# A change to a kernel

A Trainium2 kernel in Tile for eight cores. Each change is traced through the code before it is run; then its result is given, and at the end why.

## The inputs

From the reference program:

~~~python
D_MODEL = 2048
BATCH = 1
SEQ = 256
DEPTH = 1
D_A = D_MODEL // 2
D_B = D_MODEL // 2
D_C = D_MODEL // 2
GROUP = 128
N_GROUPS_B = D_B // GROUP
CHUNK = 128
CONV_A = 3
CONV_C = 31
N_BRANCH = 3
D_FF = -(-8 * D_MODEL // (3 * 256)) * 256
LN_EPS = 1e-5
DEEPNORM_ALPHA = (2 * DEPTH) ** 0.25
DEEPNORM_BETA = (8 * DEPTH) ** -0.25
D_IN = 3 * D_A + 2 * D_B + 2 * D_C + N_BRANCH * D_MODEL
SPLITS = (D_A, 2 * D_A, 3 * D_A, 3 * D_A + D_B, 3 * D_A + 2 * D_B,
          3 * D_A + 2 * D_B + D_C, 3 * D_A + 2 * D_B + 2 * D_C)
kernel_name = "hybrid_gated_conv_sgu_conformer_deepnorm"
_first_inputs = setup_float32
_narrow_inputs = setup_float32
~~~

The reference program's inputs, by name, type and shape, before any split over the cores:

~~~text
x: bfloat16 [1, 256, 2048]
ln_in_g: bfloat16 [2048]
ln_in_b: bfloat16 [2048]
w_in: bfloat16 [1, 2048, 13312]
gate_bias: bfloat16 [1, 6144]
conv_a_w: bfloat16 [1, 3, 1024]
sg_ln_g: bfloat16 [1, 1024]
sg_ln_b: bfloat16 [1, 1024]
sg_w: bfloat16 [1, 8, 128, 128]
sg_b: bfloat16 [1, 8, 128]
cc_conv_w: bfloat16 [1, 31, 1024]
cc_conv_b: bfloat16 [1, 1024]
cc_ln_g: bfloat16 [1, 1024]
cc_ln_b: bfloat16 [1, 1024]
w_branch: bfloat16 [1, 3, 1024, 2048]
w_out: bfloat16 [1, 2048, 2048]
ln_mix_g: bfloat16 [1, 2048]
ln_mix_b: bfloat16 [1, 2048]
w_ffn_in: bfloat16 [1, 2048, 11264]
w_ffn_out: bfloat16 [1, 5632, 2048]
ln_ffn_g: bfloat16 [1, 2048]
ln_ffn_b: bfloat16 [1, 2048]
~~~

## The kernel

This version passes the check below.

~~~python
import concourse.bass as bass
import concourse.tile as tile
from concourse import mybir
from concourse.replica_groups import get_hbm_peer
BF = mybir.dt.bfloat16
F32 = mybir.dt.float32
I32 = mybir.dt.int32
ALU = mybir.AluOpType
ACTF = mybir.ActivationFunctionType
ALPHA = 2.0 ** 0.25
EPS = 1e-5
W8 = ("core_a", "core_b", "hbm")
KB = 16
DEPTH = 3
NT = 23
def input_shard_spec():
    return {
        "x": (None, W8, None),
        "conv_a_w": (None, None, W8),
        "sg_ln_g": (None, W8),
        "sg_ln_b": (None, W8),
        "sg_w": (None, W8, None, None),
        "sg_b": (None, W8, None),
        "cc_conv_w": (None, None, W8),
        "cc_conv_b": (None, W8),
        "cc_ln_g": (None, W8),
        "cc_ln_b": (None, W8),
        "w_branch": (None, None, None, W8),
        "w_out": (None, None, W8),
        "ln_mix_g": (None, W8),
        "ln_mix_b": (None, W8),
        "w_ffn_out": (None, None, W8),
        "ln_ffn_g": (None, W8),
        "ln_ffn_b": (None, W8),
    }
def kernel(tc, ins, outs):
    nc = tc.nc
    out = outs[0]
    from contextlib import ExitStack
    with ExitStack() as es:
        P1 = es.enter_context(tc.sbuf_pool(name="p1", bufs=1))
        PW = es.enter_context(tc.sbuf_pool(name="pw", bufs=1))
        PT = es.enter_context(tc.sbuf_pool(name="pt", bufs=2))
        PS = es.enter_context(tc.psum_pool(name="ps", bufs=6))
        PX = es.enter_context(tc.psum_pool(name="px", bufs=2))
        pid_sp = nc.sync.partition_id()
        pid_dve = nc.vector.partition_id()
        pid_act = nc.scalar.partition_id()
        par_sp = pid_sp % 2
        par_dve = pid_dve % 2
        par_pe = nc.tensor.partition_id() % 2
        xn_all = P1.tile([128, 2, 8, 8, 32], BF, name="xn_all")
        stv_all = P1.tile([128, 8, 12], F32, name="stv_all")
        stc_all = P1.tile([128, 8, 12], F32, name="stc_all")
        yall = [P1.tile([128, 8, 256], BF, name=f"yall{n}") for n in range(3)]
        mall = [[P1.tile([128, 8, 128], BF, name=f"mall{h}{j}") for j in range(2)] for h in range(2)]
        st1_all = [P1.tile([128, 8, 6], F32, name=f"st1_{h}") for h in range(2)]
        x1all = [[P1.tile([128, 8, 128], BF, name=f"x1all{h}{j}") for j in range(2)] for h in range(2)]
        aall = [[P1.tile([128, 8, 2, 128], BF, name=f"aall{h}{c}")[:] for c in range(3 - 2 * h)] for h in range(2)]
        xn_flat = xn_all[:].rearrange("p c r k t -> p (c r k t)")
        for c in range(2):
            aall[1].insert(
                c, xn_flat[:, 2048 * c:2048 * c + 2048].rearrange("p (r i t) -> p r i t", r=8, i=2)
            )
        st2_all = [P1.tile([128, 8, 6 * (h + 1)], F32, name=f"st2_{h}") for h in range(2)]
        oall = yall
        zrecv = {nm: P1.tile([128, 256], BF, name=f"zr_{nm}") for nm in ("cg", "ca", "bv", "ac", "ah", "ab", "bu")}
        shared = [
            *zrecv.values(),
            xn_all, stv_all, stc_all, *yall, *mall[0], *mall[1], *st1_all, *x1all[0], *x1all[1], *aall[0], aall[1][2], *st2_all
        ]
        cc = es.enter_context(
            tc.collective(replica_groups=[list(range(8))], shared_outs=[t[:] for t in shared], sems=36)
        )
        es.enter_context(tc.manual_schedule())
        sem_i = [0]
        def gather(dst, src, join=None):
            if join is None:
                s = cc.sems[sem_i[0]]
                sem_i[0] += 1
                state = [s, 0, []]
            else:
                state = join.state
            state[1] += cc.remote_dma_broadcast_einops(dst, src, remote_sem=state[0], repeat="R p f -> S p R f")
            state[2].append(dst)
            def wait():
                if state[2]:
                    cc.wait_inc(state[0], state[1], acquire=state[2])
                    state[2] = []
            wait.state = state
            return wait
        def to_pair(dst, src):
            s = cc.sems[sem_i[0]]
            sem_i[0] += 1
            for arm in tc.SwitchCoreId([mybir.EngineType.Pool], n=128):
                peer = get_hbm_peer(arm.pa)
                mask = peer.peer_dma_mask
                cc.remote_dma(
                    dst, src, remote_sem=s, pid=peer.peer_pid, routing_id=peer.peer_routing_id, dma_engine_mask=mask
                )
            cc.wait_inc(s, mask.bit_count(), acquire=[dst])
        ones = P1.tile([128, 128], BF, name="ones")
        nc.vector.memset(ones[:], 1.0)
        epst = P1.tile([128, 1], F32, name="epst")
        nc.vector.memset(epst[:], EPS)
        tabs = P1.tile([128, 1], F32, name="tabs")
        def table(func):
            nc.scalar.activation(tabs[:], ones[:, 0:1], func)
        table(ACTF.Sqrt)
        xs = P1.tile([128, 512], BF, name="xs")
        nc.sync.dma_start(out=xs[:], in_=ins["x"][0].rearrange("t (q d) -> q t d", q=4))
        scr = [P1.tile([128, 256], F32, name=f"scr{i}") for i in range(2)]
        gb4 = [t[0:4, :].bitcast(BF) for t in scr]
        for t, nm in zip(gb4, ("ln_in_g", "ln_in_b")):
            nc.scalar.dma_start(out=t, in_=ins[nm].rearrange("(q d) -> q d", q=4))
        rowsB = P1.tile([49, 128], BF, name="rowsB")
        nc.scalar.dma_start(
            out=rowsB[0:6, :],
            in_=ins["gate_bias"][0].rearrange("(n r j p) -> r n j p", n=3, r=8, j=2)[bass.ds(pid_act, 1)].rearrange(
                "r n j p -> (r n) j p"
            ),
        )
        nc.scalar.dma_start(out=rowsB[6:9, :], in_=ins["conv_a_w"][0])
        nc.scalar.dma_start(out=rowsB[9:40, :], in_=ins["cc_conv_w"][0])
        ident = P1.tile([128, 128], BF, name="ident")
        nc.gpsimd.memset(ident[:], 1.0)
        nc.gpsimd.affine_select(
            out=ident[:], in_=ident[:], pattern=[[-1, 128]], compare_op=ALU.is_equal, fill=0.0, base=0,
            channel_multiplier=1,
        )
        sel = P1.tile([4, 128], BF, name="sel")
        nc.gpsimd.memset(sel[:], 1.0)
        for sign, base in ((1, 0), (-1, 31)):
            nc.gpsimd.affine_select(
                out=sel[:], in_=sel[:], pattern=[[sign, 128]], compare_op=ALU.is_ge, fill=0.0, base=base,
                channel_multiplier=-32 * sign,
            )
        o = 40
        for nm in ("cc_conv_b", "cc_ln_g", "cc_ln_b", "sg_ln_g", "sg_ln_b"):
            nc.gpsimd.dma_start(out=rowsB[o:o + 1, :], in_=ins[nm][0:1, :])
            o += 1
        for nm in ("ln_mix_g", "ln_mix_b"):
            nc.gpsimd.dma_start(out=rowsB[o:o + 2, :], in_=ins[nm][0].rearrange("(j p) -> j p", p=128))
            o += 2
        C_GB, C_CA, C_CC = 0, 6, 9
        C_CB, C_CG, C_CBB, C_SG, C_SB, C_MG, C_MB = 40, 41, 42, 43, 44, 45, 47
        warm_src = P1.tile([128, 512], BF, name="warm_src")
        nc.vector.memset(warm_src[:], 0.0)
        ypad = P1.tile([128, 286], BF, name="ypad")
        nc.vector.memset(ypad[:, 0:30], 0.0)
        chpad = P1.tile([128, 258], F32, name="chpad")
        nc.vector.memset(chpad[:, 0:2], 0.0)
        ao = [P1.tile([128, 6, 128], BF, name=f"ao{h}") for h in range(2)]
        flags = P1.tile([128, 3], F32, name="flags")
        nc.vector.memset(flags[:], 1.0)
        nc.vector.memset(flags[:, 1:2], 0.0)
        masks = P1.tile([128, 2], F32, name="masks")
        for i in range(2):
            nc.vector.tensor_copy(masks[:, i:i + 1], flags[:, bass.ds(par_dve + i, 1)])
        even, odd = masks[:, 0:1], masks[:, 1:2]
        tsum = [mall[1][h][:, 0:4, :] for h in range(2)]
        comb = P1.tile([128, 4, 32], F32, name="comb")
        c32 = P1.tile([128, 32], F32, name="c32")
        nc.vector.tensor_reduce(
            out=c32[:], in_=ident[:].rearrange("p (b t) -> p t b", b=4), axis=mybir.AxisListType.X, op=ALU.add
        )
        nc.vector.tensor_scalar(
            comb[:], c32[:].unsqueeze(1).to_broadcast([128, 4, 32]), 0.25, None, op0=ALU.mult
        )
        def warm(n):
            p = PS.tile([128, 512], F32, tag="mm", name="warm")
            for i in range(n):
                nc.tensor.matmul(p[:], warm_src[:, 0:128], warm_src[:], start=i == 0, stop=i == n - 1)
        wq = []
        depth = [DEPTH]
        def order_after(d, a):
            tc.add_manual_dep(
                d.ins, a.ins.name,
                mybir.DependencyInfo(mybir.DependencyClass.Sync, mybir.DependencyReason.DATA), reason="pace",
            )
        def wload(out_, in_, after=None):
            d = nc.sync.dma_start(out=out_, in_=in_)
            deps = [after] if after is not None else []
            if len(wq) >= depth[0]:
                deps.append(wq[-depth[0]])
            for a in deps:
                order_after(d, a)
            wq.append(d)
        win = ins["w_in"][0].rearrange("(k p) e -> p k e", p=128)
        wy = {}
        def load_y(name, sec, parts=((0, 4), (4, 8)), after=None):
            if parts[0][0] == 0:
                wy[name] = PW.tile([128, 8, 256], BF, tag="w4", bufs=7, name=f"wy_{name}")
            t = wy[name]
            for a, b in parts:
                wload(
                    t[:, a:b, :],
                    win[:, bass.ds(par_sp * 8 + a, b - a), bass.ds((pid_sp // 2) * 256 + sec * 1024, 256)],
                    after,
                )
        wg = {}
        def load_g(n):
            t = PW.tile([128, KB, 256], BF, tag="wg", bufs=3, name=f"wg{n}")
            for hf in range(4):
                ks = slice(4 * hf, 4 * hf + 4)
                wload(t[:, ks, :], win[:, ks, bass.ds(pid_sp * 256 + 7168 + n * 2048, 256)])
            wg[n] = t
        load_y("cg", 6)
        load_y("ca", 5)
        load_y("bv", 4, ((0, 4), (4, 6)))
        def newton(var, n, neg=False):
            nq = PT.tile([128, 5, 2], F32, tag="nq", bufs=4, name="nq")
            v, y, a, y1, r = (nq[:, i, 0:n] for i in range(5))
            if neg:
                nc.vector.tensor_scalar(v, var, -1.0, EPS, op0=ALU.mult, op1=ALU.add)
            else:
                nc.vector.tensor_scalar(v, var, EPS, None, op0=ALU.add)
            yield
            nc.vector.tensor_scalar(
                y.bitcast(I32), v.bitcast(I32), -0.5, 1597463007.0, op0=ALU.mult, op1=ALU.add
            )
            yield
            def vyy(y_):
                if n == 1:
                    nc.vector.scalar_tensor_tensor(out=a, in0=v, scalar=y_, in1=y_, op0=ALU.mult, op1=ALU.mult)
                    yield
                else:
                    nc.vector.tensor_tensor(out=a, in0=v, in1=y_, op=ALU.mult)
                    yield
                    nc.vector.tensor_tensor(out=a, in0=a, in1=y_, op=ALU.mult)
                    yield
            yield from vyy(y)
            nc.vector.scalar_tensor_tensor(out=y1, in0=a, scalar=-3.0, in1=y, op0=ALU.add, op1=ALU.mult)
            yield
            yield from vyy(y1)
            nc.vector.tensor_scalar(a, a, 0.0625, -0.75, op0=ALU.mult, op1=ALU.add)
            yield
            nc.vector.tensor_tensor(out=r, in0=a, in1=y1, op=ALU.mult)
            return r
        def rstd_act(var, scale=1.0, n=1):
            t = PT.tile([128, 2, 2], F32, tag="rs", name="rs")
            nc.scalar.activation(t[:, 0, 0:n], var, ACTF.Sqrt, bias=epst[:], scale=scale)
            yield
            nc.vector.reciprocal(out=t[:, 1, 0:n], in_=t[:, 0, 0:n])
            return t[:, 1, 0:n]
        def drain(gen, fill=()):
            fill = list(fill)
            while True:
                try:
                    next(gen)
                except StopIteration as e:
                    for f in fill:
                        f()
                    return e.value
                if fill:
                    fill.pop(0)()
        st = P1.tile([128, 6], F32, name="st")
        nc.vector.bn_stats(out=st[:], in_=xs[:])
        mv = P1.tile([128, 2], F32, name="mv")
        nc.vector.bn_aggr(out=mv[:], in_=st[:])
        nc.vector.scalar_tensor_tensor(
            out=mv[:, 1:2], in0=mv[:, 0:1], scalar=mv[:, 0:1], in1=mv[:, 1:2], op0=ALU.mult, op1=ALU.add
        )
        warm(6)
        grow, brow = (PS.tile([128, 512], F32, tag="mm", name=nm) for nm in ("grow", "brow"))
        nc.tensor.matmul(grow[:], sel[:], gb4[0], start=True, stop=True)
        ps = PX.tile([128, 2], F32, tag="px", name="ps_st")
        nc.tensor.matmul(ps[:], comb[:].rearrange("p b t -> p (b t)"), mv[:], start=True, stop=True)
        nc.tensor.matmul(brow[:], sel[:], gb4[1], start=True, stop=True)
        mv2 = P1.tile([128, 3], F32, name="mv2")
        nc.vector.tensor_copy(mv2[:, 0:2], ps[:])
        nc.vector.scalar_tensor_tensor(
            out=mv2[:, 2:3], in0=mv2[:, 0:1], scalar=mv2[:, 0:1], in1=mv2[:, 1:2], op0=ALU.mult, op1=ALU.subtract
        )
        xg = P1.tile([128, 512], F32, name="xg")
        xh = P1.tile([128, 512], BF, name="xh")
        def xg_half(c):
            cs = slice(256 * c, 256 * c + 256)
            def f():
                nc.vector.scalar_tensor_tensor(
                    out=xg[:, cs], in0=xs[:, cs], scalar=mv2[:, 0:1], in1=grow[:, cs], op0=ALU.subtract, op1=ALU.mult
                )
            return f
        rstd_gen = rstd_act(mv2[:, 2:3], -1.0)
        next(rstd_gen)
        for c in range(2):
            xg_half(c)()
        rstd = drain(rstd_gen)
        xnT = [P1.tile([128, 8, 32], BF, name=f"xnT{c}") for c in range(2)]
        xw = []
        warm(3)
        for c in range(2):
            cs = slice(256 * c, 256 * c + 256)
            nc.vector.scalar_tensor_tensor(
                out=xh[:, cs], in0=xg[:, cs], scalar=rstd, in1=brow[:, cs], op0=ALU.mult, op1=ALU.add
            )
            psx = PX.tile([128, 2, 4, 32], BF, tag="px", name="psx")
            for j in range(2):
                nc.tensor.transpose(
                    psx[:, j].rearrange("p q t -> p (q t)"), xh[:, (2 * c + j) * 128:(2 * c + j + 1) * 128], ident[:]
                )
            dst = xnT[c][:].rearrange("p (q j) t -> p j q t", q=4)
            if c == 0:
                cp = nc.scalar.copy(dst, psx[:])
            else:
                cp = nc.vector.tensor_copy(dst, psx[:])
            xw.append(
                gather(xn_all[:, c].rearrange("p r k t -> p r (k t)"), xnT[c][:].rearrange("p k t -> p (k t)"))
            )
        table(ACTF.Sigmoid)
        sgw = P1.tile([128, 128], BF, name="sgw")
        bs1 = P1.tile([1, 128], BF, name="bs1")
        nc.gpsimd.dma_start(out=sgw[:], in_=ins["sg_w"][0, 0])
        nc.gpsimd.dma_start(out=bs1[:], in_=ins["sg_b"][0, 0:1, :])
        depth[0] = DEPTH + 1
        load_y("bv", 4, ((6, 8),), cp)
        load_y("ac", 1)
        load_y("ah", 2)
        load_y("ab", 0)
        load_y("bu", 3)
        load_g(0)
        load_g(1)
        load_g(2)
        wb = {}
        for n in (2, 0, 1):
            t = PW.tile([128, 8, 256], BF, tag="w4", bufs=7, name=f"wb{n}")
            for hf in range(2):
                ks = slice(4 * hf, 4 * hf + 4)
                wload(t[:, ks], ins["w_branch"][0, n].rearrange("(k p) e -> p k e", p=128)[:, ks])
            wb[n] = t
        depth[0] = DEPTH
        wo = []
        for hf in range(2):
            t = PW.tile([128, 8, 256], BF, tag="w4", bufs=7, name=f"wo{hf}")
            for kk in (0, 4):
                wload(
                    t[:, kk:kk + 4],
                    ins["w_out"][0, hf * 1024 + kk * 128:hf * 1024 + kk * 128 + 512].rearrange("(k p) e -> p k e", p=128),
                )
            wo.append(t)
        wfi = ins["w_ffn_in"][0].rearrange("(k p) e -> p k e", p=128)
        wfx = PW.tile([128, KB, 768], BF, name="wfx")
        wfy = PW.tile([128, KB, 640], BF, name="wfy")
        def load_f(t, o_, u, lo, hi, ks, after=None):
            wload(t[:, ks, o_:o_ + hi - lo], wfi[:, ks, bass.ds(pid_sp * 704 + u * 5632 + lo, hi - lo)], after)
        def load_f_1(after):
            for kk in range(0, KB, 4):
                load_f(wfx, 0, 0, 0, 320, slice(kk, kk + 4), after if kk == 0 else None)
                load_f(wfy, 384, 1, 0, 256, slice(kk, kk + 4))
        def load_f_2(after):
            depth[0] = DEPTH + 1
            for kk in range(0, KB, 2):
                load_f(wfy, 0, 0, 320, 704, slice(kk, kk + 2), after if kk == 0 else None)
                load_f(wfx, 320, 1, 256, 704, slice(kk, kk + 2), after if kk == 0 else None)
            depth[0] = DEPTH
        rows = {key: P1.tile([128, 256], BF, name=f"row_{key}") for key in ("mg", "mb", "fg", "fb")}
        wfo = []
        wfo_src = ins["w_ffn_out"][0].rearrange("(r f) e -> f r e", r=8)
        def load_row(key, nm):
            nc.sync.dma_start(out=rows[key][:], in_=ins[nm][0].partition_broadcast(128))
        def load_fo(after):
            depth[0] = DEPTH + 2
            for c in range(3):
                t = PW.tile([128, 2, 8, 256], BF, tag="wg", bufs=3, name=f"wfo{c}")
                for ii in range(2):
                    i = 2 * c + ii
                    m = 128 if i < 5 else 64
                    lo = 256 if i == 5 else i * 128 + 64 * (i > 1)
                    for r in (0, 4) if i < 5 else ():
                        wload(t[:, ii, r:r + 4], wfo_src[lo:lo + m, r:r + 4], after)
                    for sd in range(2) if i == 5 else ():
                        src = wfo_src.rearrange("f (q s) e -> s f q e", s=2)[sd]
                        wload(t[64 * sd:64 * sd + 64, ii, 0:4], src[lo:lo + 64], after)
                    if i == 0:
                        load_row("mg", "ln_mix_g")
                        load_row("mb", "ln_mix_b")
                wfo.append(t)
            load_row("fg", "ln_ffn_g")
            load_row("fb", "ln_ffn_b")
        warm(3)
        psB_ = PX.tile([128, 50], BF, tag="px", name="psB_")
        nc.tensor.transpose(psB_[:, 0:49], rowsB[:], ident[0:49, 0:49])
        vB = P1.tile([128, 49], F32, name="vB")
        nc.vector.tensor_copy(vB[:], psB_[:, 0:49])
        def col(i):
            return vB[:, i:i + 1]
        diag = P1.tile([128, NT, 128], BF, name="diag")
        def make_diag(k0, k1):
            for k in range(k0, k1):
                nc.vector.tensor_scalar(diag[:, k, :], ident[:], col(C_CC + k), None, op0=ALU.mult)
        make_diag(0, 4)
        warm(4)
        korder = [q * 4 + 2 * c + j for c in range(2) for q in range(4) for j in range(2)]
        def xn(k, hs=slice(0, 8)):
            q, j = divmod(k, 4)
            return xn_all[:, j // 2, hs, 2 * q + j % 2, :]
        kh = [k for c in range(2) for k in range(8) if (k % 4) // 2 == c]
        xnh = [m[:].rearrange("p r (k t) -> p r k t", k=4) for m in mall[0]]
        for c in range(2):
            if c:
                make_diag(4, 10)
            xw[c]()
            nc.vector.tensor_copy(xnh[c], xn_all[:, c, :, bass.ds((pid_dve % 2) * 4, 4), :])
        zown = {}
        pother = {}
        def part(name, sides=(0, 1), chunks=(0, 1)):
            w = wy[name]
            for side in sides:
                if chunks[0] == 0:
                    p = PS.tile([128, 512], F32, tag="mm", name="p_own" if side else "p_other")
                    (zown if side else pother)[name] = p
                p = (zown if side else pother)[name]
                base = par_pe * 128 if side else 128 - par_pe * 128
                for i, k in enumerate(kh):
                    c = (k % 4) // 2
                    if c in chunks:
                        nc.tensor.matmul(
                            p[:, 0:256], w[:, k, bass.ds(base, 128)], xnh[c][:, :, 2 * (k // 4) + k % 2, :],
                            start=i == 0, stop=i == 7 and (side == 0 or name in ("bv", "ac")),
                        )
                if not side and chunks[-1] == 1:
                    snd = PT.tile([128, 256], BF, tag="snd", bufs=3, name="snd")
                    nc.scalar.copy(snd[:], p[:, 0:256])
                    to_pair(zrecv[name][:], snd[:])
        def fin(name):
            p = zown[name]
            nc.tensor.matmul(p[:, 0:256], ident[:], zrecv[name][:], start=False, stop=True)
            return p
        gate = [P1.tile([128, 2, 3, 128], BF, name=f"gate{h}") for h in range(2)]
        def gates(n, h):
            p = PS.tile([128, 512], F32, tag="mm", name="psg")
            for j in range(2):
                for i, k in enumerate(korder):
                    nc.tensor.matmul(
                        p[:, j * 128:(j + 1) * 128], wg[n][:, k, j * 128:(j + 1) * 128], xn(k, slice(4 * h, 4 * h + 4)),
                        start=i == 0, stop=i == KB - 1,
                    )
            for j in range(2):
                nc.scalar.activation(
                    gate[h][:, j, n, :], p[:, j * 128:(j + 1) * 128], ACTF.Sigmoid, bias=col(C_GB + 2 * n + j)
                )
        alph = P1.tile([128, 2, 128], BF, name="alph")
        nc.vector.tensor_scalar(alph[:, 0, :], ident[:], ALPHA, None, op0=ALU.mult)
        nc.vector.scalar_tensor_tensor(
            out=alph[:, 1, :], in0=ident[:], scalar=ALPHA, in1=alph[:, 0, :], op0=ALU.mult, op1=ALU.subtract
        )
        xo = P1.tile([128, 2, 8, 32], BF, name="xo")
        for j in range(2):
            nc.vector.tensor_copy(
                xo[:, j],
                xn_all[:, bass.ds(pid_dve % 2, 1), :, bass.ds((pid_dve // 2) * 2 + j, 1), :].rearrange(
                    "p c r k t -> p (c r k) t"
                ),
            )
        make_diag(10, NT)
        for c in range(2):
            part("cg", chunks=(c,))
            part("ca", chunks=(c,))
        part("bv")
        psw = PX.tile([128, 128], BF, tag="px", name="psw")
        nc.tensor.transpose(psw[:], sgw[:], ident[:])
        wT0 = P1.tile([128, 128], BF, name="wT0")
        nc.vector.tensor_copy(wT0[:], psw[:])
        wT = P1.tile([128, 128], BF, name="wT")
        nc.gpsimd.affine_select(
            out=wT[:], in_=wT0[:], pattern=[[1, 128]], compare_op=ALU.is_ge, fill=0.0, base=0, channel_multiplier=-1
        )
        p_cg = fin("cg")
        sg = xs[:].bitcast(F32)
        nc.scalar.activation(sg, p_cg[:, 0:256], ACTF.Sigmoid)
        table(ACTF.Sqrt)
        p_ca = fin("ca")
        nc.vector.tensor_tensor(out=ypad[:, 30:286], in0=p_ca[:, 0:256], in1=sg, op=ALU.mult)
        vcm = P1.tile([128, 256], BF, name="vcm")
        nc.vector.tensor_tensor(out=vcm[:], in0=zown["bv"][:, 0:256], in1=zrecv["bv"][:], op=ALU.add)
        part("ac")
        cacc = scr[1][:]
        cpart = xnT[0][:].rearrange("p k t -> p (k t)")
        def taps(k0, k1):
            for k in range(k0, k1):
                src, w = ypad[:, k:k + 256], col(C_CC + k)
                if k == NT:
                    nc.vector.tensor_scalar(cacc, src, w, col(C_CB), op0=ALU.mult, op1=ALU.add)
                else:
                    nc.vector.scalar_tensor_tensor(
                        out=cpart if k == 30 else cacc, in0=src, scalar=w, in1=cacc, op0=ALU.mult, op1=ALU.add
                    )
        taps(NT, NT + 4)
        pvt = PX.tile([128, 256], BF, tag="px", name="pvt")
        for h in range(2):
            nc.tensor.transpose(pvt[:, h * 128:(h + 1) * 128], vcm[:, h * 128:(h + 1) * 128], ident[:])
        stv = P1.tile([128, 12], F32, name="stv")
        for h in range(2):
            nc.vector.bn_stats(out=stv[:, 6 * h:6 * h + 6], in_=pvt[:, h * 128:(h + 1) * 128])
        wv = gather(stv_all[:], stv[:])
        vtok = P1.tile([128, 2, 128], BF, name="vtok")
        nc.scalar.copy(vtok[:].rearrange("p h d -> p (h d)"), pvt[:])
        taps(NT + 4, 31)
        part("ah", (0,))
        def stats2(all_):
            m = PT.tile([128, 2, 2], F32, tag="m2t", name="m2t")
            for h in range(2):
                nc.vector.bn_aggr(out=m[:, h, :], in_=all_[:, :, 6 * h:6 * h + 6])
            return m
        stc = P1.tile([128, 12], F32, name="stc")
        ytok = P1.tile([128, 2, 128], BF, name="ytok")
        pcv = [PS.tile([128, 512], F32, tag="mm", name="p_cv") for h in range(2)]
        for h in range(2):
            for k in range(NT):
                nc.tensor.matmul(
                    pcv[h][:, 0:128], ypad[:, k + 128 * h:k + 128 * h + 128], diag[:, k, :], start=k == 0, stop=False
                )
        for h in range(2):
            p = pcv[h]
            nc.tensor.matmul(p[:, 0:128], cpart[:, 128 * h:128 * h + 128], ident[:], start=False, stop=True)
            nc.vector.bn_stats(out=stc[:, 6 * h:6 * h + 6], in_=p[:, 0:128])
            nc.scalar.copy(ytok[:, h], p[:, 0:128])
        wc = gather(stc_all[:], stc[:])
        psr = PX.tile([128, 256], F32, tag="px", name="psr")
        nc.tensor.matmul(psr[:, 0:128], ones[:], wT[:], start=True, stop=True)
        nc.tensor.matmul(psr[:, 128:256], ones[0:1, :], bs1[:], start=True, stop=True)
        R2 = P1.tile([128, 128], F32, name="R2")
        nc.scalar.copy(R2[:], psr[:, 128:256])
        nc.vector.scalar_tensor_tensor(
            out=R2[:], in0=psr[:, 0:128], scalar=col(C_SB), in1=R2[:], op0=ALU.mult, op1=ALU.add
        )
        part("ah", (1,))
        acs = scr[0][:]
        nc.vector.tensor_tensor(out=acs, in0=zown["ac"][:, 0:256], in1=zrecv["ac"][:], op=ALU.add)
        def normed(wait, all_, tok, out_):
            wait()
            m = stats2(all_)
            r = drain(rstd_act(m[:, :, 1], n=2))
            for h in range(2):
                nc.vector.tensor_scalar(
                    out_[:, h], tok[:, h], m[:, h, 0:1], r[:, h:h + 1], op0=ALU.subtract, op1=ALU.mult
                )
        vh = P1.tile([128, 2, 128], BF, name="vh")
        normed(wv, stv_all, vtok, vh)
        part("ab", (0,))
        ch = P1.tile([128, 2, 128], BF, name="ch")
        normed(wc, stc_all, ytok, ch)
        table(ACTF.Sigmoid)
        p_ah = fin("ah")
        nc.vector.tensor_tensor(out=chpad[:, 2:258], in0=p_ah[:, 0:256], in1=acs, op=ALU.mult)
        cva = scr[1][:]
        nc.vector.tensor_scalar(cva, chpad[:, 0:256], col(C_CA), None, op0=ALU.mult)
        for k in (1, 2):
            nc.vector.scalar_tensor_tensor(
                out=cva, in0=chpad[:, k:k + 256], scalar=col(C_CA + k), in1=cva, op0=ALU.mult, op1=ALU.add
            )
        part("ab", (1,))
        part("bu", (0,))
        pc2 = PX.tile([128, 256], BF, tag="px", name="pc2")
        for h in range(2):
            nc.tensor.transpose(pc2[:, h * 128:(h + 1) * 128], ch[:, h], ident[:])
        yown = [P1.tile([128, 256], BF, name=f"yown{n}") for n in range(3)]
        zc = xh[:].bitcast(F32)
        sc = P1.tile([128, 256], F32, name="sc")[:]
        nc.scalar.activation(sc, pc2[:], ACTF.Sigmoid, bias=col(C_CBB), scale=col(C_CG))
        p_ab = fin("ab")
        nc.vector.tensor_scalar(zc, pc2[:], col(C_CG), col(C_CBB), op0=ALU.mult, op1=ALU.add)
        nc.vector.tensor_tensor(out=yown[2][:], in0=zc, in1=sc, op=ALU.mult)
        yw = {2: gather(yall[2][:], yown[2][:])}
        nc.vector.tensor_tensor(out=yown[0][:], in0=p_ab[:, 0:256], in1=cva, op=ALU.mult)
        yw[0] = gather(yall[0][:], yown[0][:])
        pm = PX.tile([128, 256], F32, tag="px", name="pm")
        for h in range(2):
            nc.tensor.matmul(pm[:, h * 128:(h + 1) * 128], vh[:, h], wT[:], start=True, stop=True)
        mixt = sg
        for h in range(2):
            hs = slice(h * 128, (h + 1) * 128)
            nc.vector.scalar_tensor_tensor(
                out=mixt[:, hs], in0=pm[:, hs], scalar=col(C_SG), in1=R2[:], op0=ALU.mult, op1=ALU.add
            )
        part("bu", (1,))
        gates(0, 0)
        p_bu = fin("bu")
        nc.vector.tensor_tensor(out=yown[1][:], in0=p_bu[:, 0:256], in1=mixt, op=ALU.mult)
        yw[1] = gather(yall[1][:], yown[1][:])
        gates(1, 0)
        res = [None]
        pr = PX.tile([128, 256], BF, tag="px", name="pr")
        for j in range(2):
            nc.tensor.transpose(
                pr[:, j * 128:(j + 1) * 128], xo[:, j, 4:8, :].rearrange("p r t -> p (r t)"), ident[:]
            )
        res.append(P1.tile([128, 256], F32, name="res1"))
        nc.scalar.mul(res[1][:], pr[:], ALPHA)
        gates(2, 0)
        mg = [[P1.tile([128, 128], BF, name=f"mg{h}{j}") for j in range(2)] for h in range(2)]
        mw = [[], []]
        pb, pb2, t01 = {}, {}, {}
        def branch(h, j, ns):
            hs = slice(h * 128, (h + 1) * 128)
            for n in ns:
                if n == 2:
                    pb[h, j] = PS.tile([128, 512], F32, tag="mm", name="psb")
                if n == 1 and j == 0:
                    pb2[h] = PS.tile([128, 512], F32, tag="mm", name="psb2")
                p, o_ = (pb2[h], j * 128) if n == 1 else (pb[h, j], n * 64)
                if h == 0 and j == 0:
                    yw[n]()
                for r in range(8):
                    nc.tensor.matmul(
                        p[:, o_:o_ + 128], wb[n][:, r, j * 128:(j + 1) * 128], yall[n][:, r, hs],
                        start=r == 0, stop=r == 7,
                    )
        def branch_a(h, j):
            t = PT.tile([128, 2, 128], F32, tag="ta", bufs=4, name="ta")
            nc.vector.tensor_tensor(
                out=t[:], in0=pb[h, j][:, 0:256].rearrange("p (n t) -> p n t", n=2), in1=gate[h][:, j, 0:3:2], op=ALU.mult
            )
            nc.vector.tensor_tensor(out=t[:, 0, :], in0=t[:, 0, :], in1=t[:, 1, :], op=ALU.add)
            t01[h, j] = t
        def branch_b(h):
            t = PT.tile([128, 2, 128], F32, tag="ta", bufs=4, name="tb")
            for j in range(2):
                js = slice(j * 128, (j + 1) * 128)
                nc.vector.tensor_tensor(out=t[:, j, :], in0=pb2[h][:, js], in1=gate[h][:, j, 1], op=ALU.mult)
            for j in range(2):
                last = nc.vector.tensor_tensor(out=mg[h][j][:], in0=t01[h, j][:, 0, :], in1=t[:, j, :], op=ALU.add)
                mw[h].append(gather(mall[h][j][:], mg[h][j][:]))
            return last
        r2 = [P1.tile([128, 256], F32, name=f"r2_{h}") for h in range(2)]
        def outproj(h):
            p = PS.tile([128, 512], F32, tag="mm", name="pso")
            if h == 0:
                for j in range(2):
                    lhs = xo[:, j, 0:4, :].rearrange("p r t -> p (r t)")
                    for q in range(2):
                        nc.tensor.matmul(
                            p[:, j * 128:(j + 1) * 128], lhs, alph[:, q, :], start=j == 0 and q == 0, stop=False
                        )
            for j in range(2):
                mw[h][j]()
                for r in range(8):
                    k = 2 * r + j
                    nc.tensor.matmul(
                        p[:, 0:256], mall[h][j][:, r, :], wo[k // 8][:, k % 8, :],
                        start=h == 1 and j == 0 and r == 0, stop=j == 1 and r == 7,
                    )
            xp = p[:, 0:256]
            if h:
                xp = PT.tile([128, 256], F32, tag="xp", name="xp")[:]
                nc.vector.tensor_tensor(out=xp, in0=p[:, 0:256], in1=res[h][:], op=ALU.add)
            s1 = PT.tile([128, 6], F32, tag="s1", name="s1")
            nc.vector.bn_stats(out=s1[:], in_=xp)
            return xp, gather(st1_all[h][:], s1[:])
        x1w = [None, None]
        x1o_last = [None]
        def outnorm_a(h, xp, w, act=False):
            w()
            m1 = PT.tile([128, 2], F32, tag="m1", name="m1")
            nc.vector.bn_aggr(out=m1[:], in_=st1_all[h][:])
            q1 = drain(rstd_act(m1[:, 1:2]) if act else newton(m1[:, 1:2], 1))
            xb = PT.tile([128, 256], BF, tag="xb", name="xb")
            for j in range(2):
                js = slice(j * 128, (j + 1) * 128)
                nc.vector.tensor_scalar(xb[:, js], xp[:, js], m1[:, 0:1], q1, op0=ALU.subtract, op1=ALU.mult)
            return xb
        def outnorm_b(h, xb):
            x1o = PT.tile([128, 2, 128], BF, tag="x1o", name="x1o")
            x1w[h] = []
            for j in range(2):
                pt = PX.tile([128, 128], BF, tag="px", name="pt3")
                nc.tensor.transpose(pt[:], xb[:, j * 128:(j + 1) * 128], ident[:])
                if j == 0:
                    nc.scalar.activation(
                        x1o[:, j, :], pt[:], ACTF.Identity, bias=col(C_MB + j), scale=col(C_MG + j)
                    )
                else:
                    x1o_last[0] = nc.vector.tensor_scalar(
                        x1o[:, j, :], pt[:], col(C_MG + j), col(C_MB + j), op0=ALU.mult, op1=ALU.add
                    )
                x1w[h].append(gather(x1all[h][j][:], x1o[:, j, :], x1w[h][0] if h and j else None))
        def resid2(h, xb):
            nc.vector.tensor_tensor(out=r2[h][:], in0=xb[:], in1=rows["mg"][:], op=ALU.mult)
            nc.vector.tensor_tensor(out=r2[h][:], in0=r2[h][:], in1=rows["mb"][:], op=ALU.add)
        aw = [[], []]
        def ffn_tile(h, p, o_, i, u, k, start=None, stop=None):
            if i == 5:
                lhs = wfx[:, k, 256:384]
            elif i < 2:
                lhs = wfy[:, k, 384 + i * 128:512 + i * 128] if u else wfx[:, k, i * 128:i * 128 + 128]
            else:
                lhs = wfx[:, k, 128 + i * 128:256 + i * 128] if u else wfy[:, k, i * 128 - 256:i * 128 - 128]
            nc.tensor.matmul(
                p[:, o_ + u * 128:o_ + (u + 1) * 128], lhs, x1all[h][k % 2][:, k // 2, :],
                start=k == 0 if start is None else start, stop=k == KB - 1 if stop is None else stop,
            )
        def ffn_act(h, p, o_, i):
            sl = PT.tile([128, 128], F32, tag="sl", name="sl")
            if i < 5:
                nc.scalar.activation(sl[:], p[:, o_:o_ + 128], ACTF.Silu)
                nc.vector.tensor_tensor(out=ao[h][:, i, :], in0=p[:, o_ + 128:o_ + 256], in1=sl[:], op=ALU.mult)
            else:
                nc.scalar.activation(sl[64:128, :], p[0:64, o_:o_ + 128], ACTF.Silu)
                for side, mask in ((0, even), (64, odd)):
                    nc.vector.scalar_tensor_tensor(
                        out=ao[h][side:side + 64, 5, :], in0=p[64:128, o_:o_ + 128], scalar=mask[64:128],
                        in1=sl[64:128, :], op0=ALU.mult, op1=ALU.mult,
                    )
            if i % 2 and (h, i // 2) not in ((0, 0), (1, 0)):
                send_act(h, i // 2)
        def send_act(h, c):
            aw[h].append(
                gather(
                    aall[h][c].rearrange("p r i t -> p r (i t)"),
                    ao[h][:, 2 * c:2 * c + 2, :].rearrange("p i t -> p (i t)"),
                    aw[h][0] if c == 1 else None,
                )
            )
        def ffn_in(h, blocks):
            for i in blocks:
                p = PS.tile([128, 512], F32, tag="mm", name="psf")
                nu = 2 if i < 5 else 1
                for j in range(2):
                    if i == 0:
                        x1w[h][j]()
                    for u in range(nu):
                        for r in range(8):
                            ffn_tile(
                                h, p, 0, i, u, 2 * r + j, start=j == u == r == 0, stop=j == 1 and u == nu - 1 and r == 7
                            )
                ffn_act(h, p, 0, i)
        def ffn_in_stream(h, at):
            ps_ = [PS.tile([128, 512], F32, tag="mm", name=f"pss{q}") for q in range(2)]
            where = {2: (ps_[0], 0), 3: (ps_[0], 256), 4: (ps_[1], 0), 5: (ps_[1], 256)}
            for k in range(KB):
                if k in at:
                    at[k]()
                for i in range(2, 6):
                    for u in range(2 if i < 5 else 1):
                        ffn_tile(
                            h, *where[i], i, u, k, start=k == 0 and i in (2, 4) and u == 0,
                            stop=k == KB - 1 and (i, u) in ((3, 1), (5, 0)),
                        )
            for i in range(2, 6):
                ffn_act(h, *where[i], i)
        x2_last = [None]
        def tail_sum(h):
            aw[h][2]()
            tail = aall[h][2][:, :, 1, :].rearrange("p (q s) t -> p q s t", s=2)
            nc.vector.tensor_tensor(out=tsum[h], in0=tail[:, :, 0], in1=tail[:, :, 1], op=ALU.add)
        def ffn_out(h):
            prods = [(aall[h][i // 2][:, r, i % 2, :], wfo[i // 2][:, i % 2, r, :]) for i in range(5) for r in range(8)]
            prods += [(tsum[h][:, q, :], wfo[2][:, 1, q, :]) for q in range(4)]
            x2 = PT.tile([128, 256], F32, tag="xp", name="x2")
            nh = h + 1
            aw[h][1]()
            s2 = PT.tile([128, 2, 6], F32, tag="s2", name="s2")
            for a in range(nh):
                cs = slice(a * 256 // nh, (a + 1) * 256 // nh)
                p = PS.tile([128, 512], F32, tag="mm", name="psy")
                for n_, (lhs, rhs) in enumerate(prods):
                    nc.tensor.matmul(p[:, cs], lhs, rhs[:, cs], start=n_ == 0, stop=n_ == len(prods) - 1)
                x2_last[0] = nc.vector.scalar_tensor_tensor(
                    out=x2[:, cs], in0=r2[h][:, cs], scalar=ALPHA, in1=p[:, cs], op0=ALU.mult, op1=ALU.add
                )
                nc.vector.bn_stats(out=s2[:, a, :], in_=x2[:, cs])
            return x2, gather(st2_all[h][:], s2[:, 0:nh, :].rearrange("p a s -> p (a s)"))
        def final(h, x2, w):
            w()
            m2 = PT.tile([128, 2], F32, tag="m2", name="m2")
            nc.vector.bn_aggr(out=m2[:], in_=st2_all[h][:])
            def scale():
                nc.vector.scalar_tensor_tensor(
                    out=x2[:], in0=x2[:], scalar=m2[:, 0:1], in1=rows["fg"][:], op0=ALU.subtract, op1=ALU.mult
                )
            q2 = drain(rstd_act(m2[:, 1:2]), [scale])
            fo = PT.tile([128, 256], BF, tag="fin", name="fo")
            nc.vector.scalar_tensor_tensor(
                out=fo[:], in0=x2[:], scalar=q2, in1=rows["fb"][:], op0=ALU.mult, op1=ALU.add
            )
            cuts = (0, 128) if h == 0 else (0, 64, 128)
            fw[h] = [
                (a, b, gather(oall[h][a:b], fo[a:b])) for a, b in zip(cuts, cuts[1:])
            ]
        fw = {}
        def store(h):
            for a, b, w in fw[h]:
                w()
                d = (nc.sync if a == 0 else nc.scalar).dma_start(
                    out=out[0, h * 128 + a:h * 128 + b, :], in_=oall[h][a:b].rearrange("p r e -> p (r e)")
                )
                if h == 0:
                    order_after(d, x2_last[0])
        for j in range(2):
            branch(0, j, (2, 0))
            branch_a(0, j)
        branch(1, 0, (2,))
        for j in range(2):
            branch(0, j, (1,))
        load_f_1(branch_b(0))
        gates(0, 1)
        table(ACTF.Sqrt)
        branch(1, 0, (0,))
        st0 = outproj(0)
        xb0 = outnorm_a(0, *st0, act=True)
        table(ACTF.Sigmoid)
        gates(1, 1)
        gates(2, 1)
        outnorm_b(0, xb0)
        table(ACTF.Silu)
        branch_a(1, 0)
        branch(1, 1, (2, 0))
        branch_a(1, 1)
        for j in range(2):
            branch(1, j, (1,))
        load_f_2(branch_b(1))
        ffn_in(0, (0,))
        st1 = outproj(1)
        xb1 = outnorm_a(1, *st1)
        ffn_in(0, (1,))
        load_fo(None)
        def x1_second():
            outnorm_b(1, xb1)
        ffn_in_stream(0, {5: x1_second, 9: lambda: send_act(0, 0), 11: lambda: ffn_in(1, (0, 1))})
        resid2(0, xb0)
        resid2(1, xb1)
        ffn_in(1, (2,))
        send_act(1, 0)
        ffn_in(1, range(3, 6))
        table(ACTF.Sqrt)
        tail_sum(0)
        f0 = ffn_out(0)
        tail_sum(1)
        final(0, *f0)
        f1 = ffn_out(1)
        store(0)
        final(1, *f1)
        store(1)
~~~

## The check

Each version is built for the chip and then run in the instruction-level simulator with its race detector on. The run must end, and the outputs must be finite and agree with the reference within bounds. A version can fail by a data race, a semaphore race, a deadlock, NaN or inf, wrong values, a read of memory that it has not written, or a refusal by the build. The simulator fills memory that was never written with NaN and refuses most reads of bytes that still belong to an earlier tile. Tile gives a tile its slot at its first write; tiles of one tag take their slots in the order in which the code first writes them, while other ready work may be reordered; a deadlock over slots is found when the kernel is built.

## Change 1, to the kernel above

~~~diff
--- before.py
+++ after.py
@@ -190,7 +190,7 @@
         wy = {}
         def load_y(name, sec, parts=((0, 4), (4, 8)), after=None):
             if parts[0][0] == 0:
-                wy[name] = PW.tile([128, 8, 256], BF, tag="w4", bufs=7, name=f"wy_{name}")
+                wy[name] = PW.tile([128, 8, 256], BF, tag="w4", bufs=8, name=f"wy_{name}")
             t = wy[name]
             for a, b in parts:
                 wload(
@@ -205,9 +205,18 @@
                 ks = slice(4 * hf, 4 * hf + 4)
                 wload(t[:, ks, :], win[:, ks, bass.ds(pid_sp * 256 + 7168 + n * 2048, 256)])
             wg[n] = t
+        wb = {}
+        def load_b(n):
+            t = PW.tile([128, 8, 256], BF, tag="w4", bufs=8, name=f"wb{n}")
+            for hf in range(2):
+                ks = slice(4 * hf, 4 * hf + 4)
+                wload(t[:, ks], ins["w_branch"][0, n].rearrange("(k p) e -> p k e", p=128)[:, ks])
+            wb[n] = t
+        depth[0] = 5
+        load_b(2)
         load_y("cg", 6)
         load_y("ca", 5)
-        load_y("bv", 4, ((0, 4), (4, 6)))
+        load_y("bv", 4, ((0, 4),))
         def newton(var, n, neg=False):
             nq = PT.tile([128, 5, 2], F32, tag="nq", bufs=4, name="nq")
             v, y, a, y1, r = (nq[:, i, 0:n] for i in range(5))
@@ -269,7 +278,7 @@
         nc.tensor.matmul(brow[:], sel[:], gb4[1], start=True, stop=True)
         mv2 = P1.tile([128, 3], F32, name="mv2")
         nc.vector.tensor_copy(mv2[:, 0:2], ps[:])
-        nc.vector.scalar_tensor_tensor(
+        var_op = nc.vector.scalar_tensor_tensor(
             out=mv2[:, 2:3], in0=mv2[:, 0:1], scalar=mv2[:, 0:1], in1=mv2[:, 1:2], op0=ALU.mult, op1=ALU.subtract
         )
         xg = P1.tile([128, 512], F32, name="xg")
@@ -277,20 +286,21 @@
         def xg_half(c):
             cs = slice(256 * c, 256 * c + 256)
             def f():
-                nc.vector.scalar_tensor_tensor(
+                return nc.vector.scalar_tensor_tensor(
                     out=xg[:, cs], in0=xs[:, cs], scalar=mv2[:, 0:1], in1=grow[:, cs], op0=ALU.subtract, op1=ALU.mult
                 )
             return f
         rstd_gen = rstd_act(mv2[:, 2:3], -1.0)
         next(rstd_gen)
-        for c in range(2):
-            xg_half(c)()
+        order_after(xg_half(0)(), var_op)
         rstd = drain(rstd_gen)
         xnT = [P1.tile([128, 8, 32], BF, name=f"xnT{c}") for c in range(2)]
         xw = []
         warm(3)
         for c in range(2):
             cs = slice(256 * c, 256 * c + 256)
+            if c:
+                xg_half(1)()
             nc.vector.scalar_tensor_tensor(
                 out=xh[:, cs], in0=xg[:, cs], scalar=rstd, in1=brow[:, cs], op0=ALU.mult, op1=ALU.add
             )
@@ -313,7 +323,7 @@
         nc.gpsimd.dma_start(out=sgw[:], in_=ins["sg_w"][0, 0])
         nc.gpsimd.dma_start(out=bs1[:], in_=ins["sg_b"][0, 0:1, :])
         depth[0] = DEPTH + 1
-        load_y("bv", 4, ((6, 8),), cp)
+        load_y("bv", 4, ((4, 8),), cp)
         load_y("ac", 1)
         load_y("ah", 2)
         load_y("ab", 0)
@@ -321,17 +331,12 @@
         load_g(0)
         load_g(1)
         load_g(2)
-        wb = {}
-        for n in (2, 0, 1):
-            t = PW.tile([128, 8, 256], BF, tag="w4", bufs=7, name=f"wb{n}")
-            for hf in range(2):
-                ks = slice(4 * hf, 4 * hf + 4)
-                wload(t[:, ks], ins["w_branch"][0, n].rearrange("(k p) e -> p k e", p=128)[:, ks])
-            wb[n] = t
+        load_b(0)
+        load_b(1)
         depth[0] = DEPTH
         wo = []
         for hf in range(2):
-            t = PW.tile([128, 8, 256], BF, tag="w4", bufs=7, name=f"wo{hf}")
+            t = PW.tile([128, 8, 256], BF, tag="w4", bufs=8, name=f"wo{hf}")
             for kk in (0, 4):
                 wload(
                     t[:, kk:kk + 4],
@@ -395,12 +400,7 @@
             q, j = divmod(k, 4)
             return xn_all[:, j // 2, hs, 2 * q + j % 2, :]
         kh = [k for c in range(2) for k in range(8) if (k % 4) // 2 == c]
-        xnh = [m[:].rearrange("p r (k t) -> p r k t", k=4) for m in mall[0]]
-        for c in range(2):
-            if c:
-                make_diag(4, 10)
-            xw[c]()
-            nc.vector.tensor_copy(xnh[c], xn_all[:, c, :, bass.ds((pid_dve % 2) * 4, 4), :])
+        make_diag(4, 10)
         zown = {}
         pother = {}
         def part(name, sides=(0, 1), chunks=(0, 1)):
@@ -414,22 +414,29 @@
                 for i, k in enumerate(kh):
                     c = (k % 4) // 2
                     if c in chunks:
+                        if xw[c]:
+                            xw[c]()
+                            xw[c] = None
                         nc.tensor.matmul(
-                            p[:, 0:256], w[:, k, bass.ds(base, 128)], xnh[c][:, :, 2 * (k // 4) + k % 2, :],
-                            start=i == 0, stop=i == 7 and (side == 0 or name in ("bv", "ac")),
+                            p[:, 0:256], w[:, k, bass.ds(base, 128)],
+                            xn_all[:, c, :, bass.ds(par_pe * 4 + 2 * (k // 4) + k % 2, 1), :].rearrange(
+                                "p r k t -> p (r k) t"
+                            ),
+                            start=i == 0, stop=i == 7,
                         )
                 if not side and chunks[-1] == 1:
                     snd = PT.tile([128, 256], BF, tag="snd", bufs=3, name="snd")
                     nc.scalar.copy(snd[:], p[:, 0:256])
                     to_pair(zrecv[name][:], snd[:])
-        def fin(name):
-            p = zown[name]
-            nc.tensor.matmul(p[:, 0:256], ident[:], zrecv[name][:], start=False, stop=True)
-            return p
+        def total(name, dst):
+            nc.vector.tensor_tensor(out=dst, in0=zown[name][:, 0:256], in1=zrecv[name][:], op=ALU.add)
+        sums = [xg[:, 256 * i:256 * i + 256] for i in range(2)]
         gate = [P1.tile([128, 2, 3, 128], BF, name=f"gate{h}") for h in range(2)]
-        def gates(n, h):
+        def gates(n, h, between=None):
             p = PS.tile([128, 512], F32, tag="mm", name="psg")
             for j in range(2):
+                if j and between:
+                    between()
                 for i, k in enumerate(korder):
                     nc.tensor.matmul(
                         p[:, j * 128:(j + 1) * 128], wg[n][:, k, j * 128:(j + 1) * 128], xn(k, slice(4 * h, 4 * h + 4)),
@@ -444,6 +451,10 @@
         nc.vector.scalar_tensor_tensor(
             out=alph[:, 1, :], in0=ident[:], scalar=ALPHA, in1=alph[:, 0, :], op0=ALU.mult, op1=ALU.subtract
         )
+        make_diag(10, NT)
+        for c in range(2):
+            part("cg", chunks=(c,))
+            part("ca", chunks=(c,))
         xo = P1.tile([128, 2, 8, 32], BF, name="xo")
         for j in range(2):
             nc.vector.tensor_copy(
@@ -452,11 +463,11 @@
                     "p c r k t -> p (c r k) t"
                 ),
             )
-        make_diag(10, NT)
-        for c in range(2):
-            part("cg", chunks=(c,))
-            part("ca", chunks=(c,))
         part("bv")
+        sg = xs[:].bitcast(F32)
+        total("cg", sg)
+        nc.scalar.activation(sg, sg, ACTF.Sigmoid)
+        table(ACTF.Sqrt)
         psw = PX.tile([128, 128], BF, tag="px", name="psw")
         nc.tensor.transpose(psw[:], sgw[:], ident[:])
         wT0 = P1.tile([128, 128], BF, name="wT0")
@@ -465,14 +476,10 @@
         nc.gpsimd.affine_select(
             out=wT[:], in_=wT0[:], pattern=[[1, 128]], compare_op=ALU.is_ge, fill=0.0, base=0, channel_multiplier=-1
         )
-        p_cg = fin("cg")
-        sg = xs[:].bitcast(F32)
-        nc.scalar.activation(sg, p_cg[:, 0:256], ACTF.Sigmoid)
-        table(ACTF.Sqrt)
-        p_ca = fin("ca")
-        nc.vector.tensor_tensor(out=ypad[:, 30:286], in0=p_ca[:, 0:256], in1=sg, op=ALU.mult)
+        total("ca", sums[0])
+        nc.vector.tensor_tensor(out=ypad[:, 30:286], in0=sums[0], in1=sg, op=ALU.mult)
         vcm = P1.tile([128, 256], BF, name="vcm")
-        nc.vector.tensor_tensor(out=vcm[:], in0=zown["bv"][:, 0:256], in1=zrecv["bv"][:], op=ALU.add)
+        total("bv", vcm[:])
         part("ac")
         cacc = scr[1][:]
         cpart = xnT[0][:].rearrange("p k t -> p (k t)")
@@ -526,7 +533,7 @@
         )
         part("ah", (1,))
         acs = scr[0][:]
-        nc.vector.tensor_tensor(out=acs, in0=zown["ac"][:, 0:256], in1=zrecv["ac"][:], op=ALU.add)
+        total("ac", acs)
         def normed(wait, all_, tok, out_):
             wait()
             m = stats2(all_)
@@ -538,11 +545,11 @@
         vh = P1.tile([128, 2, 128], BF, name="vh")
         normed(wv, stv_all, vtok, vh)
         part("ab", (0,))
+        total("ah", chpad[:, 2:258])
         ch = P1.tile([128, 2, 128], BF, name="ch")
         normed(wc, stc_all, ytok, ch)
         table(ACTF.Sigmoid)
-        p_ah = fin("ah")
-        nc.vector.tensor_tensor(out=chpad[:, 2:258], in0=p_ah[:, 0:256], in1=acs, op=ALU.mult)
+        nc.vector.tensor_tensor(out=chpad[:, 2:258], in0=chpad[:, 2:258], in1=acs, op=ALU.mult)
         cva = scr[1][:]
         nc.vector.tensor_scalar(cva, chpad[:, 0:256], col(C_CA), None, op0=ALU.mult)
         for k in (1, 2):
@@ -558,11 +565,11 @@
         zc = xh[:].bitcast(F32)
         sc = P1.tile([128, 256], F32, name="sc")[:]
         nc.scalar.activation(sc, pc2[:], ACTF.Sigmoid, bias=col(C_CBB), scale=col(C_CG))
-        p_ab = fin("ab")
         nc.vector.tensor_scalar(zc, pc2[:], col(C_CG), col(C_CBB), op0=ALU.mult, op1=ALU.add)
         nc.vector.tensor_tensor(out=yown[2][:], in0=zc, in1=sc, op=ALU.mult)
         yw = {2: gather(yall[2][:], yown[2][:])}
-        nc.vector.tensor_tensor(out=yown[0][:], in0=p_ab[:, 0:256], in1=cva, op=ALU.mult)
+        total("ab", sums[0])
+        nc.vector.tensor_tensor(out=yown[0][:], in0=sums[0], in1=cva, op=ALU.mult)
         yw[0] = gather(yall[0][:], yown[0][:])
         pm = PX.tile([128, 256], F32, tag="px", name="pm")
         for h in range(2):
@@ -575,8 +582,8 @@
             )
         part("bu", (1,))
         gates(0, 0)
-        p_bu = fin("bu")
-        nc.vector.tensor_tensor(out=yown[1][:], in0=p_bu[:, 0:256], in1=mixt, op=ALU.mult)
+        total("bu", sums[1])
+        nc.vector.tensor_tensor(out=yown[1][:], in0=sums[1], in1=mixt, op=ALU.mult)
         yw[1] = gather(yall[1][:], yown[1][:])
         gates(1, 0)
         res = [None]
@@ -665,14 +672,9 @@
             for j in range(2):
                 pt = PX.tile([128, 128], BF, tag="px", name="pt3")
                 nc.tensor.transpose(pt[:], xb[:, j * 128:(j + 1) * 128], ident[:])
-                if j == 0:
-                    nc.scalar.activation(
-                        x1o[:, j, :], pt[:], ACTF.Identity, bias=col(C_MB + j), scale=col(C_MG + j)
-                    )
-                else:
-                    x1o_last[0] = nc.vector.tensor_scalar(
-                        x1o[:, j, :], pt[:], col(C_MG + j), col(C_MB + j), op0=ALU.mult, op1=ALU.add
-                    )
+                x1o_last[0] = nc.vector.tensor_scalar(
+                    x1o[:, j, :], pt[:], col(C_MG + j), col(C_MB + j), op0=ALU.mult, op1=ALU.add
+                )
                 x1w[h].append(gather(x1all[h][j][:], x1o[:, j, :], x1w[h][0] if h and j else None))
         def resid2(h, xb):
             nc.vector.tensor_tensor(out=r2[h][:], in0=xb[:], in1=rows["mg"][:], op=ALU.mult)
@@ -800,8 +802,7 @@
         xb0 = outnorm_a(0, *st0, act=True)
         table(ACTF.Sigmoid)
         gates(1, 1)
-        gates(2, 1)
-        outnorm_b(0, xb0)
+        gates(2, 1, lambda: outnorm_b(0, xb0))
         table(ACTF.Silu)
         branch_a(1, 0)
         branch(1, 1, (2, 0))
~~~

### Trace

1. Hunks in order.
- Tag `w4` goes from 7 to 8 slots. `load_b` is new, `load_b(2)` runs first, `depth[0] = 5`, and `bv` is split 4+4.
- `xg_half` returns its instruction. Half 0 is ordered after `var_op`, and half 1 moves into the c loop.
- `wb0` and `wb1` load after `load_g(2)`; `wo` takes `bufs=8`.
- `xnh` and its DVE copies into `mall[0]` go. `part` waits on `xw[c]` and reads `xn_all` directly at a PE register offset.
- `fin` becomes `total`, a DVE add, with `sums` as the halves of `xg`. Every `part` group stops at i == 7.
- `gates` gains `between`. The `xo` copies move after the cg/ca loop, and `make_diag` calls move.
- Users of `fin` are rewritten. `outnorm_b` uses DVE for both j, and `outnorm_b(0)` runs inside `gates(2, 1)`.

2. Space: does the eighth slot (4096 bytes per partition) fit? Bytes per partition, small tiles padded to 32.
- P1, shared tiles: xn_all 8192, stv/stc_all 768, yall 12288, mall 8192, st1 384, x1all 8192, aall 16384, st2 576, zrecv 3584. Sum 58560.
- P1, to rowsB/ident/sel: ones 256, epst and tabs 64, xs 1024, scr 2048, the three rows 768. Sum 62720.
- P1, to xnT: warm_src 1024, ypad 576, chpad 1056, ao 3072, flags and masks 64, comb 512, c32 128, st/mv/mv2 96, xg 2048, xh 1024, xnT 1024. Sum 73344.
- P1, to xo: sgw and bs1 512, rows 2048, vB 224, diag 5888, gate 3072, alph 512, xo 1024. Sum 86624.
- P1, rest: wT0/wT 512, vcm 512, stv/stc 128, vtok 512, ytok 512, R2 512, vh/ch 1024, yown 1536, sc 1024, res1 1024, mg 1024, r2 2048. Sum 96992.
- PW: w4 32768, wg 24576, wfx 24576, wfy 20480. Sum 102400.
- PT: nq 256, rs 64, snd 1536, m2t 64, ta 4096, xp 2048, s1 64, m1 64, xb 1024, x1o 1024, sl 1024, s2 128, m2 64, fin 1024. Sum 12480.
- Total 211872, against 212992 (208 KiB, which the Trainium skill's SBUF page gives as about what remains after the descriptor scratch). About 1.1 KiB stays free. It fits, narrowly; any reservation by `tc.collective` is not printed.

3. Slots of `w4`. First writes are wb2, cg, ca, bv, ac, ah, ab, bu, which fill eight. Then come wb0, wb1, wo0, wo1. Can wb0 deadlock? wb2 is held until `branch(1, 1, (2, 0))`, which follows reads of wb0. A strict ring would therefore make wb0 wait for wb2 for ever. Slots come from a free pool, however, and cg is released after `part("cg", chunks=(1,))`. So wb0 takes cg's slot, wb1 ca's, wo0 bv's and wo1 ac's. None of those releases needs wb0. No cycle under free-pool allocation; this point carries some risk.

4. `wload` pacing. With depth 5, the loads wb2 (2), cg (2), ca (2), bv (1) make the sixth depend on the first and the seventh on the second. The later `bv` (4,8) waits on `cp`, which is the c = 1 vector copy and depends on no weight. Edges point only to earlier entries of `wq`. `load_y("bv", ..., ((4, 8),), cp)` finds `wy["bv"]` from the first call, and the parts 0:4 and 4:8 cover it all.

5. Start-up. `var_op` is issued before `xg_half(0)`, so the new edge runs forward. At c = 1, `xg_half(1)()` writes columns 256:512 before the `xh` operation reads them. `grow` stays live longer: the `mm` tiles warm, grow, brow, warm, warm, warm number exactly six, and the first `p_other` reuses one already finished. No PE work needed by `xg_half(1)` waits on that reuse.

6. `part` indexing. `kh` = 0,1,4,5,2,3,6,7. The former operand was `xnh[c]`, indices par*4 to par*4+3, at 2*(k//4)+k%2. The new offset is `par_pe * 4 + 2 * (k // 4) + k % 2`: k=0 gives par*4, k=5 gives par*4+3, and k=7 (c=1) gives par*4+3. The same bytes. The shape [128,8,1,32] becomes [128,8,32], 256 columns, with r stepping 256 elements. Partitions come from dim 0 alone. The moving operand is bf16 in SBUF, and the register offset is a PE value, as in the existing `bass.ds(base, 128)`.

7. Who waits before each read of `xn_all`? `part("cg", chunks=(0,))` calls `xw[0]()` before its first matmul and sets None. `part("ca", chunks=(0,))` finds None, after an already traced acquire. `part("cg", chunks=(1,))` calls `xw[1]()`. The moved `xo` copies come after both, and `gates` later still. Had `xo` stayed above the loop it would have read without an acquire; the diff moves it below.

8. Accumulation. For cg, i=0..3 run in chunk 0 and i=4..7 in chunk 1, with ca's group between, in another `mm` tile and so another bank. The start at i=0 clears only its own bank, as the PSUM page states. With `fin` gone, `stop=i == 7` closes every group. `total` then reads one PSUM input and one SBUF bf16 input on VectorE, which respects the limit of one PSUM tensor.

9. Does each `total` follow its data? cg, ca and bv come after `part("bv")`; ac after `part("ac")`; ah after both `part("ah", (0,))` and `(1,)`; ab after `(1,)`; bu after `part("bu", (1,))`. Each `zrecv` is acquired inside `to_pair`. `total("cg", sg)` overwrites `xs`, last read by `xg_half(1)`; the Sigmoid then runs in place. `sums[0]` serves ca, then ab, after ypad consumed it; `sums[1]` serves bu. `chpad[:, 2:258]` is written, then multiplied in place, before the taps.

10. A cycle from DVE waiting on the peer earlier? `total("cg")` precedes the `wT0` copy, on which Pool's `affine_select` depends. Pool's sends and waits for cg, ca and bv are all traced before that select, and ACT's `snd` copies precede the Sigmoid that waits on DVE. Both peers run the same order. PE's `psw` transpose takes a `px` slot of the `psx`/`psB_` era. No cycle. The semaphore count is unchanged: no gather or `to_pair` was added.

11. Late hunks. In `outnorm_b`, `tensor_scalar` for j = 0 has the form j = 1 already had: a PSUM bf16 read, fp32 columns, an SBUF bf16 result. Inside `gates(2, 1)` the transposes land in `px` banks while group j=0 of `p` is closed and j=1 not begun. `xb0` is computed before, and `between` is called once, so `x1w[0]` is filled before `ffn_in(0, (0,))`.

12. Aliasing across cores: `aall[1][0:2]` lies on `xn_all`. A peer's `send_act(1, ...)` needs x1 of half 1 from every core. That comes from `outnorm_b(1)`, behind `gates(2, 1)` on the same PE, whose matmuls complete in program order. The new early PE reads lie further back. `mall[0]` loses its local writes and is filled by the gathers that `mw` waits for.

13. Weighing. No certain fault appears. The riskiest new access is the direct PE read of `xn_all`, closed by `xw[c]()` ahead of the matmul. What remains is the 1.1 KiB margin and the reliance on free-pool slots for wb0. A pass is the forecast; a build-time failure is the next most likely result.

Verdict before the run: it passes the check (chance of passing: 82 in 100).

### Result

The version passed the check.

## Why change 1 passed

A near version failed with a data race:

~~~text
concourse.bass_interp.WorkerRaceCondition: Worker process crashed during simulation: 2 (exit code 1), 3 (exit code 1), 7 (exit code 1), 8 (exit code 1)
Worker 2 raised bass_rust.RaceCondition: Multi-core race on xn_all_117: prior op issued by core 1, current op issued by core 1 (detected on core 1)
READ(xn_all_117) without proper synchronization with prior op WRITE(xn_all_117) that updates collective_1_88 to 2, but this READ only waited on collective_1_88 >= 0.
[cut]
~~~

From that version to this one:

~~~diff
--- before.py
+++ after.py
@@ -452,4 +452,8 @@
             out=alph[:, 1, :], in0=ident[:], scalar=ALPHA, in1=alph[:, 0, :], op0=ALU.mult, op1=ALU.subtract
         )
+        make_diag(10, NT)
+        for c in range(2):
+            part("cg", chunks=(c,))
+            part("ca", chunks=(c,))
         xo = P1.tile([128, 2, 8, 32], BF, name="xo")
         for j in range(2):
@@ -460,8 +464,4 @@
                 ),
             )
-        make_diag(10, NT)
-        for c in range(2):
-            part("cg", chunks=(c,))
-            part("ca", chunks=(c,))
         part("bv")
         sg = xs[:].bitcast(F32)
~~~

The place that could break is the first read of `xn_all`. The kernel before the change called `xw[c]()` in the `xnh` loop, ahead of the `xo` copies. The change removes that loop and calls `xw[c]()` inside `part`, before a chunk's first matmul.

`cc.wait_inc` here executes nothing; it makes this core's later reads and writes of the `acquire=` buffers wait for the count (a settled fact from the tools). So the place of the call in program order decides. `part("cg", chunks=(0,))` calls `xw[0]()` and `part("cg", chunks=(1,))` calls `xw[1]()`. In this version the `xo` copies, which on VectorE read the chunk of `xn_all` that the core's parity selects (`bass.ds(pid_dve % 2, 1)`), follow that loop and so stand after both acquires.

The near version differs only in order: the `xo` copies and `make_diag(10, NT)` stand before the `part` loop, so no acquire has been declared when the `xo` copies read `xn_all`. Its message fits: a READ of `xn_all_117` "only waited on collective_1_88 >= 0" against a WRITE raising it to 2. The reading instruction is not named, but the `xo` copies are the only reads of `xn_all` that stand before an acquire in that version: every `part` matmul follows its own, and `gates` comes later.

The PE reads, at index `par_pe * 4 + 2 * (k // 4) + k % 2`, select the same elements as the removed copies and the old matmul index did together, so the values read do not change.

On a chip. No chip run of this version is shown, and a pass in the simulator leaves that open.

The trace in hindsight. The forecast was right. Step 7 decided it: it placed `xw[0]()` and `xw[1]()` before every read and stated that `xo` above the loop "would have read without an acquire", which is the near version's race. Step 13 then ranked the PE read as riskiest, though the reader exposed in the near version was the `xo` copy.

One false phrase, step 10: "Pool's sends and waits for cg, ca and bv". There are sends only; `cc.wait_inc` here puts no wait on Pool.

The byte sums in step 2 recount to 211872, leaving about 1,000 bytes. The pass settles two doubts: the unprinted collective reservation still fits, and `wb0` gets a slot while `wb2` is live. The free-pool reading rested on a stated property of Tile, the reservation on unprinted lines.

To carry over. When a change moves a declared wait from one early place into a later helper, list every reader of the acquired buffer on any engine and check that each stands after the helper's first call for that chunk.
